# A change to a kernel

A Trainium2 kernel in raw Bass. Each change is traced through the code before it is run; then its result is given, and at the end why.

## The inputs

From the reference program:

~~~python
D_MODEL = 1024
BATCH = 1
SEQ = 256
DEPTH = 1
DEC_BATCH = 8
DEC_SEQ = 1
PAST_LEN = 1024
PAGE_SIZE = 128
H_A = 8
DH_A = 64
Q_BLOCK = 128
FORGET_BIAS = 7.0
H_B = 4
DK_B = 64
DV_B = 128
GLA_RANK = 16
GLA_TAU = 16.0
GLA_CHUNK = 64
N_EXPERTS = 32
TOP_K = 4
D_FF = 1024
SWIGLU_LIMIT = 7.0
SWIGLU_ALPHA = 1.702
MOE_BLOCK = 128
RMS_EPS = 1e-6
W_A = H_A * DH_A
WK_B = H_B * DK_B
WV_B = H_B * DV_B
IN_SIZES = (W_A, W_A, W_A, H_A, WK_B, WK_B, WV_B, WV_B, GLA_RANK, D_MODEL, D_MODEL)
D_IN = sum(IN_SIZES)
kernel_name = "fox_gla_parallel_moe_adaln_step"
_drawn_inputs = setup_inputs
def setup_inputs(seed: int = 0) -> dict:
    key = jax.random.key(seed)
    ks = jax.random.split(key, 40)
    n_pages = PAST_LEN // PAGE_SIZE
    n_phys = (DEC_BATCH * n_pages * 5) // 4
    f32 = jnp.float32
    def nrm(k, shape, scale):
        return jax.random.normal(k, shape, f32) * scale
    L = DEPTH
    d = D_MODEL
    inputs = {
        "x_prompt": nrm(ks[0], (BATCH, SEQ, d), 1.0),
        "x_sample": nrm(ks[1], (DEC_BATCH, DEC_SEQ, d), 1.0),
        "c_prompt": nrm(ks[2], (BATCH, d), 1.0),
        "c_sample": nrm(ks[3], (DEC_BATCH, d), 1.0),
        "cache_k": nrm(ks[4], (L, n_phys, PAGE_SIZE, H_A, DH_A), 1.0),
        "cache_v": nrm(ks[5], (L, n_phys, PAGE_SIZE, H_A, DH_A), 1.0),
        "cache_logf": jax.nn.log_sigmoid(FORGET_BIAS + nrm(ks[6], (L, n_phys, PAGE_SIZE, H_A), 1.0)),
        "state_gla": nrm(ks[7], (L, DEC_BATCH, H_B, DK_B, DV_B), 0.5),
        "page_table": jax.random.permutation(ks[8], n_phys)[:DEC_BATCH * n_pages]
                          .reshape(DEC_BATCH, n_pages).astype(jnp.int32),
        "g_mix": 1.0 + nrm(ks[9], (L, d), 0.01),
        "g_ffn": 1.0 + nrm(ks[10], (L, d), 0.01),
        "g_final": 1.0 + nrm(ks[11], (d,), 0.01),
        "w_ada": nrm(ks[12], (L, d, 6 * d), 0.5 * d ** -0.5),
        "b_ada": nrm(ks[13], (L, 6 * d), 0.01),
        "w_in": nrm(ks[14], (L, d, D_IN), d ** -0.5),
        "b_f": FORGET_BIAS + nrm(ks[15], (L, H_A), 0.5),
        "w_alpha": nrm(ks[16], (L, GLA_RANK, WK_B), GLA_RANK ** -0.5),
        "b_alpha": nrm(ks[17], (L, WK_B), 0.5),
        "g_gla": 1.0 + nrm(ks[18], (L, WV_B), 0.01),
        "w_branch": nrm(ks[19], (L, W_A + WV_B, d), W_A ** -0.5),
        "w_o": nrm(ks[20], (L, d, d), d ** -0.5),
        "w_router": nrm(ks[21], (L, d, N_EXPERTS), d ** -0.5),
        "b_router": nrm(ks[22], (L, N_EXPERTS), 0.01),
        "w_gu": nrm(ks[23], (L, N_EXPERTS, d, 2 * D_FF), d ** -0.5),
        "b_gu": nrm(ks[24], (L, N_EXPERTS, 2 * D_FF), 0.01),
        "w_d": nrm(ks[25], (L, N_EXPERTS, D_FF, d), D_FF ** -0.5),
        "b_d": nrm(ks[26], (L, N_EXPERTS, d), 0.01),
    }
    return inputs
def setup_inputs(seed=0):
    import zlib
    import numpy as np
    out = dict(_drawn_inputs(seed))
    spreads = {}
    factors = {'cache_k': 6.706,
     'cache_v': 5.467,
     'cache_logf': 200.0,
     'g_mix': 3.969,
     'g_ffn': 13.88,
     'g_final': 187.055,
     'g_gla': 30.05,
     'b_router': 24.821,
     'b_gu': 100.561,
     'b_d': 200.0}
    for name, (base, spread) in spreads.items():
        noise = np.random.default_rng([zlib.crc32(name.encode()), seed]).standard_normal(out[name].shape)
        drawn = base * np.exp(spread * noise) if base else spread * noise
        out[name] = __import__('jax').numpy.asarray(drawn.astype(out[name].dtype))
    for name, factor in factors.items():
        out[name] = (out[name] * factor).astype(out[name].dtype)
    return out
~~~

## The kernel

This version passes the check below. Parts that the changes do not touch are left out, as marked.

~~~python
from contextlib import ExitStack
import concourse.bass as bass
import numpy as np
from concourse import mybir
F32 = mybir.dt.float32
I32 = mybir.dt.int32
U32 = mybir.dt.uint32
ALU = mybir.AluOpType
ACT = mybir.ActivationFunctionType
AX_X = mybir.AxisListType.X
P = 128
D = 1024
KT = D // P
TP = 256
NS = 8
T = TP + NS
HA, DH = 8, 64
WA = HA * DH
HB, DK, DV = 4, 64, 128
CH = 64
NCH = TP // CH
# ... lines 22 to 27 left out
MAX_ROUNDS = -(-TP // PCAP)
# ... lines 29 to 33 left out
EXP_CLAMP = 80.0
QA, KA, VA, FA = 0, 512, 1024, 1536
# ... lines 36 to 44 stand in the diff
       "rb": (RB, 512), "ga0": (GA, 512), "ga1": (GA + 512, 512), "gb0": (GB, 512), "gb1": (GB + 512, 512)}
SLOTS = 6
SLOT = 512 * KT
H2_BANKS = (0, 1, 6, 7)
LAST = ["gb1", "ada11", "wb0", "wb1", "wo0", "wo1"]
# ... lines 50 to 54 left out
def decoder_step(nc, x_prompt, x_sample, c_prompt, c_sample, cache_k, cache_v, cache_logf, state_gla,
# ... lines 56 to 59 left out
    with ExitStack() as ctx:
# ... lines 61 to 64 left out
        ps = ctx.enter_context(nc.psum_tensor("ps", [P, 8, 512], F32))
        ring = sb("ring", [P, SLOTS, SLOT])
        ident = sb("ident", [P, P])
        ones = sb("ones", [P, P])
        before = sb("before", [P, P])
        after = sb("after", [P, P])
# ... lines 71 to 85 left out
        zone = sb("zone", [P, 10560])
        k_tok = sb("k_tok", [P, 3, WA])
        v_tok = sb("v_tok", [P, 2, WA])
# ... lines 89 to 97 left out
        def part(base, rows, off, *dims):
            n = int(np.prod(dims))
            ap = base[rows, off:off + n]
            if len(dims) == 2:
                return ap.rearrange("p (a b) -> p a b", b=dims[1])
            if len(dims) == 3:
                return ap.rearrange("p (a b c) -> p a b c", b=dims[1], c=dims[2])
            return ap
        ALLP = slice(0, P)
        q_dram = nc.dram_tensor("q_dram", [NS, WA], F32).ap()
        vb_dram = nc.dram_tensor("vb_dram", [NS, HB * DV], F32).ap()
        qT = part(zone, ALLP, 0, 4, T)
        kT = part(zone, ALLP, 1056, 4, T)
# ... lines 111 to 133 left out
        q_first = tok[:, :, :].rearrange("p a (b c) -> p (a b) c", c=WA)
# ... lines 135 to 173 left out
        def tiny(rows, *dims):
            off = at[0]
# ... lines 176 to 186 left out
        qk_new = tiny(P, HA, NS)
# ... lines 188 to 215 left out
        vector_full, vector_free = sem("vector_full"), sem("vector_free")
# ... lines 217 to 219 left out
        def sig(name):
            if name not in named:
                named[name] = sem("s_" + name)
            return named[name]
        v_index, a_index, q_index = {}, {}, {}
# ... lines 225 to 227 left out
        for item in ITEMS:
# ... lines 229 to 262 left out
        def _(pe):
# ... lines 264 to 268 left out
            def vector_filled(ins, name):
                ins.then_inc(vector_full, 1)
                v_index[name] = len(v_index) + 1
            def scalar_bank(ahead=0):
                n = len(a_index) + ahead
                if n >= 2:
                    pe.wait_ge(scalar_free, n - 1)
                return ps[:, n % 2, :]
            def scalar_filled(ins, name):
                ins.then_inc(scalar_full, 1)
                a_index[name] = len(a_index) + 1
            def from_vector(name):
                pe.wait_ge(vector_free, v_index[name])
            def from_scalar(name):
                pe.wait_ge(scalar_free, a_index[name])
# ... lines 284 to 292 left out
            pe.wait_ge(sig("ident"), 1)
# ... lines 294 to 307 left out
            def modulate(first, bank, n_parts):
                for n in n_parts:
                    item = f"ada{first + n}"
                    arrived(pe, item)
                    w = slot_ap(item)[:, 0:4096].rearrange("p (k c) -> p k c", k=2)
                    for kk in range(2):
                        for q in range(4):
                            ins = pe.matmul(bank[32 * q:32 * q + 32, :], cT[:, 2 * n + kk, :],
                                            w[:, kk, q * 512:(q + 1) * 512], start=(n == 0 and kk == 0),
                                            stop=(n == 3 and kk == 1), skip_group_check=True)
                    if n < 3:
                        release(ins, item)
                    else:
                        ins.then_inc(sig(f"mod{first // 4}_full"), 1)
                        freed[item] = (sig(f"mod{first // 4}_full"), 1)
            def turn_modulation(n):
                pe.wait_ge(sig(f"mod{n}_rows"), 1)
                bank = vector_bank()
                for j in range(4):
                    ins = transpose(bank[:, j * P:(j + 1) * P], mod_rows[:, j * P:(j + 1) * P])
                vector_filled(ins, f"modT{n}")
            from_vector("cT")
            modulate(0, ps[:, 5, :], range(2))
# ... lines 331 to 336 left out
            modulate(0, ps[:, 5, :], range(2, 4))
            turn_modulation(0)
            def project(item, col, width, name, last=False, free=True):
# ... lines 340 to 348 left out
                if last and free:
                    freed[item] = (scalar_full, len(a_index))
            def tiles(item, first, name, numbers, free=True):
                for i in numbers:
                    project(item, WIN[item][0] + first + i * P, P, f"{name}{i}",
                            last=(first + (i + 1) * P == WIN[item][1]), free=free)
            arrived(pe, "qa")
            tiles("qa", 0, "q", range(2))
            pe.wait_ge(sig("qa_second"), 16)
# ... lines 358 to 373 stand in the diff
            w_alr = thin[:, KT * HA:KT * 24].rearrange("p (k c) -> p k c", k=KT)
            for k in range(KT):
                pe.matmul(bank[0:HA, 0:T], w_f[:, k, :], hT[:, k, :], start=(k == 0), stop=(k == KT - 1),
                          skip_group_check=True)
# ... lines 378 to 384 stand in the diff
            pe.wait_ge(sig("small_loads"), 32)
            for i in range(2):
# ... lines 387 to 396 stand in the diff
                ins = transpose(bank[:, h * 64:(h + 1) * 64], lf_rows[:, h:h + HA * (PAGE - 1) + 1:HA])
            vector_filled(ins, "past_lf")
            def to_tokens(name, src, t):
                from_scalar(f"{name}3")
# ... lines 401 to 405 left out
            arrived(pe, "fqk")
            tiles("fqk", 0, "qb", [0])
            to_tokens("k", kT, 0)
            tiles("fqk", 0, "qb", [1])
            to_tokens("k", kT, 1)
# ... lines 411 to 417 left out
            pe.wait_ge(sig("qk_new"), 1)
            bank = vector_bank()
            pe.matmul(bank[:, 0:HA * NS], ones[:, :], qk_new.rearrange("p a b -> p (a b)"), start=True, stop=True)
# ... lines 421 to 423 left out
            tiles("fqk", 256, "kb", [0])
            to_tokens("k", kT, 2)
# ... lines 426 to 430 left out
            tiles("fqk", 256, "kb", [1])
# ... lines 432 to 435 left out
            arrived(pe, "vb")
            tiles("vb", 0, "vb", [0])
            to_tokens("v", vT, 1)
            tiles("vb", 0, "vb", [1])
            to_tokens("v", vT, 2)
            tiles("vb", 0, "vb", range(2, 4))
            arrived(pe, "rb")
            tiles("rb", 0, "rb", [0])
            from_scalar("vb3")
            bank = vector_bank()
            for h in range(HB):
                ins = transpose(bank[0:NS, h * DV:(h + 1) * DV], vbT[:, h, TP:T])
            vector_filled(ins, "vb_rows")
            tiles("rb", 0, "rb", range(1, 4))
            def pair_scores(i):
                banks = [vector_bank(), vector_bank(ahead=1)]
                last = [None, None]
                for t in range(2):
                    c0, n = (0, P) if t == 0 else (P, 2 * P)
                    for f in range(2):
                        half = slice(64 * f, 64 * f + 64)
                        pe.matmul(banks[f][:, c0:c0 + n], qT[half, i, t * P:(t + 1) * P], kT[half, i, 0:n],
                                  start=True, stop=False)
                    for f in range(2):
                        half, row = slice(64 * f, 64 * f + 64), 64 * f + 2 * i + f
# ... lines 461 to 471 left out
            def head_values(h):
                from_scalar(f"turned{h}")
                if h % 2 == 0:
                    pv_bank[0] = vector_bank()
                half = slice(64 * (h % 2), 64 * (h % 2) + 64)
                out = pv_bank[0][half, :]
# ... lines 478 to 486 left out
            gate_tiles = [(item, m) for item in ("ga0", "ga1", "gb0", "gb1") for m in range(4)]
            def gate_tile():
                item, m = gate_tiles.pop(0)
                if m == 0:
                    arrived(pe, item)
                project(item, WIN[item][0] + m * P, P, f"{item}_{m}", last=(m == 3))
            def cached_values(i):
# ... lines 494 to 496 left out
                v = slot_ap(item)[:, 0:PAGES * WA].rearrange("p (j c) -> p j c", j=PAGES)
# ... lines 498 to 509 left out
            from_scalar("v_tok2")
            for _ in range(4):
                gate_tile()
            for s in range(11):
# ... lines 514 to 523 left out
                if s == 5:
                    pe.wait_ge(sig("dec_probs"), 1)
                    bank = vector_bank()
                    vector_filled(pe.matmul(bank[:, :], ones[:, :], dec_scores[:, :, :].rearrange("p a b -> p (a b)"),
                                            start=True, stop=True), "dec_sums")
# ... lines 529 to 542 stand in the diff
                for c in (2 * c2, 2 * c2 + 1):
                    for h in range(HB):
                        i, other = h // 2, 64 - 64 * (h % 2)
                        c0 = (c % 2) * 256 + i * DV
                        ins = pe.matmul(bank[other:other + 64, c0:c0 + DV], vbT[:, h, c * CH:(c + 1) * CH],
                                        ident[:, :], start=True, stop=True)
# ... lines 549 to 551 left out
            for i in range(2):
                banks, last = [vector_bank(), vector_bank(ahead=1)], [None, None]
                for c in range(NCH):
                    for f in range(2):
                        half, other = slice(64 * f, 64 * f + 64), slice(64 - 64 * f, 128 - 64 * f)
                        last[f] = pe.matmul(banks[f][other, c * CH:(c + 1) * CH], e_k[half, i * NCH + c, :],
                                            e_q[half, i * NCH + c, :], start=True, stop=True)
# ... lines 559 to 562 left out
            for i in range(2):
                for c in range(NCH):
                    for f in range(2):
                        half, other = slice(64 * f, 64 * f + 64), slice(64 - 64 * f, 128 - 64 * f)
                        c0 = (i * NCH + c) * 64
                        last[f] = pe.matmul(banks[f][other, c0:c0 + 64], al_d[half, i * NCH + c, :],
                                            ident[half, 64 * f:64 * f + 64], start=True, stop=True)
# ... lines 570 to 572 left out
            gate_tile()
            from_scalar("kd_tok1")
            for i in range(2):
                banks, last = [vector_bank(), vector_bank(ahead=1)], [None, None]
                for c in range(NCH):
                    for f in range(2):
                        half, other = slice(64 * f, 64 * f + 64), slice(64 - 64 * f, 128 - 64 * f)
                        last[f] = pe.matmul(banks[f][half, c * DV:(c + 1) * DV], kd_tok[other, i, c, :],
# ... lines 581 to 585 left out
            def gla_output(h):
                other = slice(64 - 64 * (h % 2), 128 - 64 * (h % 2))
# ... lines 588 to 598 left out
            gate_tile()
            pe.wait_ge(sig("state_new"), 1)
            state = slot_ap("state")[:, 0:NS * 2 * DV].rearrange("p (b i v) -> p b i v", b=NS, i=2)
            bank = vector_bank()
            out = bank[:, 0:64].rearrange("p (i f b) -> p i f b", i=2, f=2, b=16)[:, :, :, 0:NS]
            for b in range(NS):
                for i in range(2):
                    ins = pe.matmul(out[:, i, :, b], state[:, b, i, :], qb_new[:, i, b, :],
                                    start=True, stop=True)
# ... lines 608 to 613 stand in the diff
                vector_filled(pe.matmul(bank[:, 0:T], ones[:, :], ob_sq[:, h, :], start=True, stop=True),
# ... lines 615 to 623 stand in the diff
            wb = [slot_ap(f"wb{n}")[:, 0:4096].rearrange("p (k c) -> p k c", k=4) for n in range(2)]
            for m in range(KT):
# ... lines 626 to 633 left out
                if m == 0:
                    turn_modulation(2)
                if m == 4:
# ... lines 637 to 639 left out
                    for k in range(KT):
                        pe.matmul(bank[:, 0:NE], modT[:, 24 + k, 0:1].to_broadcast([P, P]), w_r[:, k, :],
# ... lines 642 to 646 left out
            freed["wb0"] = freed["wb1"] = (vector_full, len(v_index))
            pe.wait_ge(sig("mixed"), 1)
            arrived(pe, "wo0")
            arrived(pe, "wo1")
# ... lines 651 to 661 left out
            def token_squares(sq, last):
# ... lines 663 to 665 left out
                return pe.matmul(ps[:, 5, 99:99 + NS], ones[:, :], sq[:, TP:T],
# ... lines 667 to 675 left out
            freed["wo0"] = freed["wo1"] = (vector_full, len(v_index))
# ... lines 677 to 688 left out
            pe.wait_ge(scalar_free, len(a_index))
# ... lines 690 to 702 left out
            pe.wait_ge(vector_free, len(v_index))
# ... lines 704 to 889 left out
        def _(act):
# ... lines 891 to 904 left out
            def take(name):
                act.wait_ge(scalar_full, a_index[name])
                return ps[:, (a_index[name] - 1) % 2, :]
            def copy_out(dst, name, rows=P, cols=T, func=ACT.Copy, scale=1.0):
                bank = take(name)
                src = bank[0:rows, 0:cols]
                if len(dst.shape) == 3:
                    src = src.rearrange("p (a b) -> p a b", b=dst.shape[2])
                nc.scalar.activation(dst, src, func, scale=scale).then_inc(scalar_free, 1)
# ... lines 914 to 927 left out
            act.wait_ge(sig("x_var"), 1)
            nc.scalar.activation(rstd, rstd, ACT.Sqrt).then_inc(sig("x_rms"), 1)
# ... lines 930 to 936 stand in the diff
            for k in range(1, KT, 2):
                nc.scalar.activation(hT[:, k, 0:TP], hT[:, k, 0:TP], ACT.Identity, bias=modT[:, k, 0:1],
# ... lines 939 to 947 stand in the diff
                copy_out(vT[:, i, :], f"v{i}")
            log1p_exp(al_nabs, "al_nabs", "al_log")
            copy_out(vT[:, 3, :], "v3")
            def token_rows(name, t):
                dst = k_tok if name == "k" else v_tok
                out = dst[:, t, :] if t < 2 else k_new_rows if name == "k" else v_new_rows
                copy_out(out, f"{name}_tok{t}", rows=TOK_TILES[t][1], cols=512)
            copy_out(qbT[:, 0, :], "qb0", scale=DK ** -0.5)
            token_rows("k", 0)
            copy_out(qbT[:, 1, :], "qb1", scale=DK ** -0.5)
            token_rows("k", 1)
            copy_out(kbT[:, 0, :], "kb0")
            token_rows("k", 2)
            copy_out(kbT[:, 1, :], "kb1")
            token_rows("v", 0)
            copy_out(vbT[:, 0, :], "vb0")
            token_rows("v", 1)
            copy_out(vbT[:, 1, :], "vb1")
# ... lines 966 to 975 left out
            for i in range(2, 4):
                copy_out(vbT[:, i, :], f"vb{i}")
            for i in range(4):
                copy_out(rbT[:, i, :], f"rb{i}", func=ACT.Silu)
# ... lines 980 to 987 left out
            def head_turned(h):
                if h >= 2 and h % 2 == 0:
                    act.wait_ge(sig("pv_even"), h // 2)
                if h >= 2 and h % 2 == 1:
                    act.wait_ge(vector_full, v_index[f"o{h // 2 - 1}"])
                copy_out(attn[:, 2 + h % 2, :], f"turned{h}", cols=3 * P)
            gate_names = [f"{item}_{m}" for item in ("ga0", "ga1", "gb0", "gb1") for m in range(4)]
            def take_gates(n, func=ACT.Sigmoid):
                for _ in range(n):
                    name = gate_names.pop(0)
                    m = 4 * int(name[2]) + int(name[4])
                    copy_out(gaT[m] if name[1] == "a" else gbT[:, m, :], name, func=func)
            act.wait_ge(sig("stored_early"), 16 * 6)
            take_gates(4)
            for s in range(HA + 1):
# ... lines 1003 to 1007 left out
                if s == 4:
# ... lines 1009 to 1021 stand in the diff
                    other = slice(64 - 64 * f, 128 - 64 * f)
# ... lines 1023 to 1027 left out
            for f in range(2):
                other = slice(64 - 64 * f, 128 - 64 * f)
# ... lines 1030 to 1038 stand in the diff
                    act.wait_ge(sig(x_ready), k + 1)
                    nc.scalar.activation(sq_zone[:, k, :], xT[:, k, :], ACT.Square).then_inc(sig(sq_ready), 1)
# ... lines 1041 to 1071 left out
            def sigmoid(q, par):
                act.wait_ge(sig("gate_ready"), q * 2 + (par + 1))
                nc.scalar.activation(sig_v, gate_v, ACT.Sigmoid, scale=ALPHA).then_inc(sig("sig_ready"), 1)
# ... lines 1075 to 1120 left out
            act.wait_ge(vector_free, v_index["x2_ss"])
# ... lines 1122 to 1126 left out
        def _(dve):
# ... lines 1128 to 1132 left out
            def take(name):
                dve.wait_ge(vector_full, v_index[name])
                return ps[:, 2 + (v_index[name] - 1) % 3, :]
            def give(ins, name, then_read=False):
                ins.then_inc(vector_free, 1)
                if then_read:
                    dve.wait_ge(vector_free, v_index[name])
            V = nc.vector
            vec = {name: vecT[:, r0:r0 + n] for name, (r0, n) in VEC_ROWS.items()}
            def across(ap, n):
                return ap.unsqueeze(2).to_broadcast([ap.shape[0], ap.shape[1], n])
            V.memset(ssq, 1.0).then_inc(sig("ssq_ones"), 1)
            V.memset(qk_new, 0.0)
# ... lines 1146 to 1157 left out
            dve.wait_ge(sig("ident"), 1)
            V.tensor_reduce(head_of_row, ident[:, :].rearrange("p (q h) -> p h q", h=32)[:, 0:HA, :], AX_X, ALU.add)
            for t in range(3):
                ins = V.tensor_scalar(rstd_diag[:, t, :], ident[:, :], rstd[:, t:t + 1], None, ALU.mult)
            ins.then_inc(sig("rstd_diag"), 1)
            def modulation(n):
                bank = take(f"modT{n}")
                b = vec["b_ada"][:, 16 * n:16 * n + 16].rearrange("p (q j) -> p q j", j=4)
                give(V.tensor_tensor(modT[:, 16 * n:16 * n + 16, :].rearrange("p (q j) c -> p q j c", j=4),
                                     bank.rearrange("p (j q c) -> p q j c", j=4, q=4)[:, :, :, 0:9],
                                     b.unsqueeze(3).to_broadcast([P, 4, 4, 9]), ALU.add),
                     f"modT{n}", then_read=True)
# ... lines 1170 to 1172 left out
            modulation(0)
# ... lines 1174 to 1176 left out
            chain(V.tensor_tensor(hT[:, :, TP:T], hT[:, :, TP:T], gain1[:, :, 1:9], ALU.mult))
            chain(V.tensor_tensor(hT[:, :, TP:T], hT[:, :, TP:T], modT[:, 0:KT, 1:9], ALU.add))
            for k in range(0, KT, 2):
                V.tensor_scalar(hT[:, k, 0:TP], hT[:, k, 0:TP], gain1[:, k, 0:1], modT[:, k, 0:1], ALU.mult,
                                ALU.add).then_inc(sig("h_even"), 1)
# ... lines 1182 to 1188 stand in the diff
                kc = slot_ap(f"K{b}")[:, part_no * n * WA:(part_no + 1) * n * WA]\
                    .rearrange("p (j c) -> p j c", c=WA)
                q_row = q_first[:, b, :] if b < 6 else q_last[:, b - 6, :]
                chain(V.tensor_tensor(kc, kc, q_row.unsqueeze(1).to_broadcast([P, n, WA]), ALU.mult))
                V.tensor_reduce(dec_scores[:, b:HA * NS:NS, part_no * n:(part_no + 1) * n]
                                .rearrange("p h j -> p j h"),
# ... lines 1195 to 1206 stand in the diff
                V.tensor_copy(alrT, bank[32:48, 0:T]).then_inc(sig("alrT"), 1)
                give(V.tensor_scalar(fT, bank[0:HA, 0:T], b_f_col[:, 0:1], None, ALU.add), "falr", then_read=True)
# ... lines 1209 to 1211 left out
            def forget_end():
                dve.wait_ge(sig("f_log"), 1)
                chain(V.tensor_tensor(fT, fT, f_nabs, ALU.subtract))
                chain(V.tensor_tensor_scan(neg_cum[0:HA, 0:TP], ones[0:HA, 0:1].to_broadcast([HA, TP]), fT[:, 0:TP],
                                           0.0, ALU.mult, ALU.subtract))
                V.tensor_copy(neg_cum[64:64 + HA, 0:TP], neg_cum[0:HA, 0:TP])
                V.tensor_tensor(f_diag, across(ident[0:HA, 0:HA], NS),
                                fT[:, TP:T].unsqueeze(1).to_broadcast([HA, HA, NS]), ALU.mult)\
# ... lines 1220 to 1227 left out
            def decay_sums():
                dve.wait_ge(sig("al_log"), 1)
                chain(V.tensor_tensor(al_x, al_x, al_nabs, ALU.subtract))
                V.tensor_scalar(la_new, al_x[:, :, TP:T], 1.0 / TAU, None, ALU.mult).then_inc(sig("la_new"), 1)
                chain(V.tensor_scalar(e_q.rearrange("p (i c) t -> p i (c t)", i=2), al_x[:, :, 0:TP], 1.0 / TAU, None,
# ... lines 1233 to 1236 left out
                chain(V.tensor_tensor(al_d, al_b, al_b[:, :, CH // 2 - 1:CH // 2].to_broadcast([P, 2 * NCH, CH]),
                                      ALU.subtract))
                V.tensor_scalar(al_d, al_d, EXP_CLAMP, -EXP_CLAMP, ALU.min, ALU.max).then_inc(sig("al_d"), 1)
            qb_p = qbT[:, :, 0:TP].rearrange("p i (c t) -> p i c t", t=CH)
            kb_p = kbT[:, :, 0:TP].rearrange("p i (c t) -> p i c t", t=CH)
            def by_tile(ap):
                return ap.rearrange("p (i c) t -> p i c t", i=2)
            def decayed_rows():
                dve.wait_ge(scalar_free, a_index["kb1"])
# ... lines 1246 to 1248 left out
                V.tensor_tensor(al_d, al_b[:, :, CH - 1:CH].to_broadcast([P, 2 * NCH, CH]), al_b, ALU.subtract)\
                    .then_inc(sig("al_rest"), 1)
            def state_queries():
                dve.wait_ge(sig("al_exp"), 3)
                chain(V.memset(moving, 0.0))
                for f in range(2):
                    half = slice(64 * f, 64 * f + 64)
                    ins = V.tensor_tensor(moving[half, f:HB:2, :].rearrange("p i (c t) -> p i c t", t=CH),
                                          by_tile(e_b[half, :, :]), qb_p[half, :, :, :], ALU.mult)
# ... lines 1258 to 1260 left out
                V.tensor_tensor(by_tile(al_d), by_tile(al_d), kb_p, ALU.mult).then_inc(sig("kd"), 1)
            keys_half(0, 0)
# ... lines 1263 to 1271 stand in the diff
            dve.wait_ge(keys_used, 2 * 2)
            give(V.tensor_copy(past_lf, take("past_lf")[:, :].rearrange("p (a j) -> p a j", j=PAGES)), "past_lf",
# ... lines 1274 to 1290 left out
            give(V.tensor_tensor(past_bias, take("in_page_suffix")[:, :].rearrange("p (a j) -> p a j", j=PAGES),
                                 f_new.rearrange("p h b -> p (h b)").unsqueeze(2).to_broadcast([P, HA * NS, PAGES]),
# ... lines 1293 to 1318 left out
            def head_mask(h):
                bank = take(f"scores{h}")
                if h >= 2:
                    dve.wait_ge(scalar_full, a_index[f"turned{h - 2}"])
# ... lines 1323 to 1351 left out
            for s in range(10):
                if s < HA:
                    head_mask(s)
                if s == 1:
                    bank = take("dec_maxT")
                    give(V.tensor_reduce(dec_m, bank[0:64, 0:P], AX_X, ALU.max), "dec_maxT", then_read=True)
                    V.tensor_scalar(dec_diag, ident[0:64, 0:64], dec_m, None, ALU.mult).then_inc(sig("dec_diag"), 1)
# ... lines 1359 to 1365 left out
                if s == 5:
# ... lines 1367 to 1373 left out
                    for f in range(2):
                        half = slice(64 * f, 64 * f + 64)
# ... lines 1376 to 1389 left out
            for i in range(2):
                for f in range(2):
                    other = slice(64 - 64 * f, 128 - 64 * f)
                    bank = take(f"A{i}{f}")
                    give(V.copy_predicated(moving[other, 2 * i + f, :].rearrange("p (c t) -> p c t", t=CH),
                                           keep_s_le_t[other, :].bitcast(U32).unsqueeze(1).to_broadcast([CH, NCH, CH]),
                                           bank[other, 0:TP].rearrange("p (c t) -> p c t", t=CH)), f"A{i}{f}")
            add_values(0)
            for i in range(2):
                kv = [take(f"kv{i}{f}") for f in range(2)]
                for c in range(NCH):
                    for f in range(2):
                        half, h = slice(64 * f, 64 * f + 64), 2 * i + f
                        new = stack[half, c + 1, h, :] if c < NCH - 1 else gla_S[half, NCH - 1, i, :]
                        if c == 0:
                            ins = V.tensor_copy(new, kv[f][half, 0:DV])
                        else:
                            ins = V.scalar_tensor_tensor(out=new, in0=stack[half, c, h, :],
                                                         scalar=e_b[half, i * NCH + c, CH - 1:CH],
                                                         in1=kv[f][half, c * DV:(c + 1) * DV], op0=ALU.mult, op1=ALU.add)
# ... lines 1410 to 1413 left out
            dve.wait_ge(vector_free, v_index["kv11"])
            state = slot_ap("state")[:, 0:NS * 2 * DV].rearrange("p (b i v) -> p b i v", b=NS, i=2)
            arrived(dve, "state")
            dve.wait_ge(sig("a_new"), 1)
            chain(V.tensor_tensor(state, state, la_new.rearrange("p i b -> p b i").unsqueeze(3)
                                  .to_broadcast([P, NS, 2, DV]), ALU.mult))
            for f in range(2):
                half = slice(64 * f, 64 * f + 64)
                ins = V.tensor_copy(qb_new[half, :, :, f], qbT[half, :, TP:T])
            dve.wait_ge(sig("v_all"), 32)
            v_all = slot_ap("state")[:, NS * 2 * DV:2 * NS * 2 * DV].rearrange("p (b i v) -> p b i v", b=NS, i=2)
            chain(V.tensor_tensor(v_all, v_all, kbT[:, :, TP:T].rearrange("p i b -> p b i").unsqueeze(3)
                                  .to_broadcast([P, NS, 2, DV]), ALU.mult))
            V.tensor_tensor(state, state, v_all, ALU.add).then_inc(sig("state_new"), 1)
            mask_values(1)
            for h in range(HB):
                give(V.tensor_copy(obT[:, h, 0:TP], take(f"ob{h}")[:, 0:TP]), f"ob{h}")
# ... lines 1431 to 1433 left out
            for f in range(2):
                half = slice(64 * f, 64 * f + 64)
                ins = V.tensor_tensor(oT[half, :, TP:T], o_new[half, :, :], inv4[half, :, f, :], ALU.mult)
            ins.then_inc(sig("oT"), 1)
            bank = take("ob_new")
            give(V.tensor_copy(obT[:, :, TP:T], bank[:, 0:64].rearrange("p (h b) -> p h b", h=4)[:, :, 0:NS]),
# ... lines 1440 to 1446 left out
            chain(V.tensor_tensor(obT, obT, ob_rs, ALU.mult))
            for h in range(HB):
# ... lines 1449 to 1454 stand in the diff
                give(V.tensor_tensor(gbT[:, m, :], take(f"y1_{m}")[:, 0:T], gbT[:, m, :], ALU.mult), f"y1_{m}",
                     then_read=True)
                ins = V.tensor_tensor(hT[:, m, :], hT[:, m, :], gbT[:, m, :], ALU.add)
                if m == 0:
                    modulation(2)
# ... lines 1460 to 1462 left out
                    V.tensor_tensor(wr_gain, w_r, gain2[:, :, 0:1].to_broadcast([P, KT, NE]), ALU.mult)\
# ... lines 1464 to 1473 left out
            def set_rows(q):
                V.tensor_copy(expert_row, ident[:, bass.ds(q * 4, 4)].unsqueeze(2).to_broadcast([P, 4, CAP]))\
                    .then_inc(sig("rows_ready"), 1)
            set_rows(0)
            for m in range(KT):
# ... lines 1479 to 1487 left out
                V.tensor_tensor(tmp, branch[:, TP:T], modT[:, gate, 1:9], ALU.mult)
                give(V.scalar_tensor_tensor(out=xT[:, m, 0:TP], in0=branch[:, 0:TP], scalar=modT[:, gate, 0:1],
                                            in1=xT[:, m, 0:TP], op0=ALU.mult, op1=ALU.add), f"out{m}",
                     then_read=True)
                V.tensor_tensor(xT[:, m, TP:T], xT[:, m, TP:T], tmp, ALU.add).then_inc(sig("x1"), 1)
                dve.wait_ge(sig("x1"), m + 1)
                V.tensor_tensor(xs_gain[:, m, :], xT[:, m, TP:T], gain2[:, m, 1:9], ALU.mult)\
# ... lines 1495 to 1509 left out
            chain(V.tensor_copy(keys8[:, :, 4:8], top8[:, :, 0:1].to_broadcast([P, 3, 4])))
# ... lines 1511 to 1627 left out
            for m in range(KT):
                V.scalar_tensor_tensor(out=xT[:, m, 0:TP], in0=acc[:, m, 0:TP], scalar=modT[:, 40 + m, 0:1],
                                       in1=xT[:, m, 0:TP], op0=ALU.mult, op1=ALU.add).then_inc(sig("x2"), 1)
# ... lines 1631 to 1638 left out
        def _(sp):
# ... lines 1640 to 1642 left out
            def load(item):
                earlier = slot_before(item)
                if item[0] not in "KV" and earlier is not None:
                    sp.wait_ge(*freed[earlier])
                    if earlier == "state":
# ... lines 1648 to 1657 left out
                elif item == "qa":
# ... lines 1659 to 1662 left out
                elif item in WIN:
# ... lines 1664 to 1667 left out
                elif item[0] in "KV":
# ... lines 1669 to 1673 left out
                elif item == "state":
# ... lines 1675 to 1685 left out
            for item in ITEMS:
                load(item)
                if item == "ada0":
# ... lines 1689 to 1692 left out
                if item == "K0":
                    w_in_rows = w_in[0].rearrange("(k p) c -> p k c", p=P)
# ... lines 1695 to 1701 stand in the diff
                                               (v_tok, v_new_rows, v_prompt, v_sample)):
                        store(d_p[0, 0].rearrange("(t p) h d -> p t (h d)", p=P), src[:, 0:2, :])
# ... lines 1704 to 1746 left out
            for g in range(2):
                cols = slice(g * 512, (g + 1) * 512)
                sp.wait_ge(scalar_free, a_index[f"y_tok1{g}"])
                sp.dma_start(y_prompt[0].rearrange("(t p) d -> p t d", p=P)[:, :, cols], tok[:, 0:2, cols])\
                    .then_inc(sig("stored"), 16)
                sp.wait_ge(scalar_free, a_index[f"y_tok2{g}"])
                sp.dma_start(y_sample.rearrange("b s d -> (b s) d")[:, cols], tok[0:NS, 2, cols])\
# ... lines 1754 to 1757 left out
        def _(pool):
            nc.gpsimd.memset(ident[:, :], 0.0).then_inc(gstep, 1)
# ... lines 1760 to 1763 left out
            nc.gpsimd.affine_select(out=ident[:, :], in_=ident[:, :], compare_op=ALU.not_equal, fill=1.0,
                                    base=0, pattern=[[-1, P]], channel_multiplier=1).then_inc(sig("ident"), 1)
# ... lines 1766 to 1783 left out
            arrived(pool, "ka")
            second_half("K0")
# ... lines 1786 to 1792 stand in the diff
                second_half(f"K{b}")
            pool.wait_ge(vector_free, v_index["vb_rows"])
# ... lines 1795 to 1798 left out
            arrived(pool, "state")
            for f in range(2):
                nc.gpsimd.dma_start(
                    slot_ap("state")[64 * f:64 * f + 64, NS * 2 * DV:2 * NS * 2 * DV]
# ... lines 1803 to 1808 left out
            nc.gpsimd.dma_start(gla_sample[0].rearrange("b (i f) k v -> (f k) (b i) v", f=2),
                                slot_ap("state")[:, 0:NS * 2 * DV].rearrange("p (a v) -> p a v", v=DV))\
                .then_inc(sig("state_stored"), 16)
            pool.wait_ge(vector_free, v_index["kv11"])
# ... lines 1813 to 1815 left out
            pool.wait_ge(vector_free, v_index[f"ob{HB - 1}"])
# ... lines 1817 to 1828 left out
_OUTS = [(1, TP, D), (NS, 1, D), (1, 1, TP, HA, DH), (1, 1, TP, HA, DH), (1, 1, TP, HA), (1, 1, HB, DK, DV),
# ... lines 1830 to 1844 left out
~~~

## The check

Each version is built for the chip and then run in the instruction-level simulator with its race detector on. The run must end, and the outputs must be finite and agree with the reference within bounds. A version can fail by a data race, a semaphore race, a deadlock, NaN or inf, wrong values, a read of memory that it has not written, or a refusal by the build. The simulator fills memory that was never written with NaN and refuses most reads of bytes that still belong to an earlier tile. The race detector takes semaphore waits and drains, with what follows from them, as order. Queue order serves between TensorE's matmuls and transposes, except in the row-tile case below; on another engine it does not order a compute instruction's write after an earlier compute instruction's read, whatever the distance. It also counts as data races, when nothing orders them, two engines on one PSUM bank and 32-partition quadrant, reads included; two matmuls from different row tiles of one tiling mode into one bank and quadrant; and two Pool instructions in which different Q7 cores both read or both write the same 16 partitions, the cores being counted from each operand's start partition. A wait on an engine's compute instruction covers its earlier compute instructions. Most reads of SBUF or PSUM bytes last written under another tensor's name are refused, padding included.

## Change 1, to the kernel above

~~~diff
--- before.py
+++ after.py
@@ -36,9 +36,9 @@
 QB, KB, VB = 1544, 1800, 2056
 RB, ALR, GA, GB = 2568, 3080, 3096, 4120
 TOK_TILES = [(0, 128), (128, 128), (256, 8)]
-RING = ("ada0:0 ada1:1 ada2:2 ada3:3 qa:4 ka:5 ada4:0 ada5:1 K0:2 ada6:3 va:4 K1:0 ada7:1 fqk:5 K2:3 K3:2 vb:1 K4:4 "
-        "rb:0 K5:3 K6:5 K7:2 ga0:4 ga1:1 V0:3 V1:0 V2:5 V3:2 state:4 V4:3 V5:0 V6:5 V7:2 gb0:1 gb1:3 ada8:0 ada9:5 "
-        "ada10:2 ada11:4 wb0:1 wb1:0 wo0:5 wo1:2")
+RING = ("ada0:0 ada1:1 ada2:2 ada3:3 qa:4 ka:5 K0:0 va:1 K1:2 fqk:3 K2:4 K3:0 vb:5 K4:2 rb:1 K5:4 K6:3 ga0:0 K7:5 "
+        "ga1:2 ada4:4 ada5:1 ada6:3 V0:0 V1:5 V2:4 V3:1 state:3 gb0:0 V4:5 V5:4 V6:1 V7:2 ada7:5 gb1:4 ada8:1 ada9:2 "
+        "ada10:3 ada11:5 wb0:0 wb1:1 wo0:2 wo1:3")
 ITEMS = [pair.split(":")[0] for pair in RING.split()]
 SLOT_OF = {pair.split(":")[0]: int(pair.split(":")[1]) for pair in RING.split()}
 WIN = {"qa": (QA, 512), "ka": (KA, 512), "va": (VA, 512), "fqk": (QB, 512), "vb": (VB, 512),
@@ -358,16 +358,18 @@
             tiles("qa", 0, "q", range(2, 4))
             arrived(pe, "ka")
             tiles("ka", 0, "k", [0])
+            from_scalar("q3")
+            for b in range(2):
+                bank = scalar_bank()
+                for i in range(4):
+                    ins = pe.matmul(bank[:, i * P:(i + 1) * P], qT[:, i, TP + b:TP + b + 1].to_broadcast([P, P]),
+                                    ident[:, :], start=True, stop=True)
+                scalar_filled(ins, f"q_all_{b}")
             bank = vector_bank()
-            from_scalar("q3")
             for i in range(4):
                 ins = transpose(bank[0:NS, i * P:(i + 1) * P], qT[:, i, TP:T])
             vector_filled(ins, "q_rows")
             tiles("ka", 0, "k", [1])
-            modulate(4, ps[:, 7, :], [0])
-            tiles("ka", 0, "k", [2])
-            modulate(4, ps[:, 7, :], [1])
-            tiles("ka", 0, "k", [3])
             pe.wait_ge(sig("thin_columns"), 32)
             bank = vector_bank()
             w_f = thin[:, 0:KT * HA].rearrange("p (k c) -> p k c", k=KT)
@@ -378,7 +380,8 @@
                 ins = pe.matmul(bank[32:48, 0:T], w_alr[:, k, :], hT[:, k, :], start=(k == 0), stop=(k == KT - 1),
                                 skip_group_check=True)
             vector_filled(ins, "falr")
-            modulate(4, ps[:, 7, :], [2])
+            tiles("ka", 0, "k", [2])
+            tiles("ka", 0, "k", [3])
             arrived(pe, "va")
             tiles("va", 0, "v", [0])
             pe.wait_ge(sig("alrT"), 1)
@@ -387,10 +390,7 @@
                 bank = vector_bank()
                 vector_filled(pe.matmul(bank[:, 0:T], w_alpha_sb[32:48, i * P:(i + 1) * P], alrT[:, :],
                                         start=True, stop=True), f"alpha{i}")
-            modulate(4, ps[:, 7, :], [3])
-            tiles("va", 0, "v", range(1, 3))
-            turn_modulation(1)
-            tiles("va", 0, "v", [3])
+            tiles("va", 0, "v", range(1, 4))
             pe.wait_ge(sig("lf_rows"), 16)
             bank = vector_bank()
             for h in range(HA):
@@ -529,14 +529,17 @@
                     pe.wait_ge(sig("values_cleared"), 1)
                 if s in (0, 2):
                     gate_tile()
+                elif s in (1, 3, 4):
+                    modulate(4, ps[:, 7, :], [{1: 0, 3: 1, 4: 2}[s]])
                 elif 5 <= s < 9:
                     cached_values(s - 5)
+                if s in (7, 8):
+                    gate_tile()
                 if 1 <= s <= HA:
                     head_turn(s - 1)
                 if s % 2 == 1 and 3 <= s < HA + 3:
                     head_values(s - 3)
                     head_values(s - 2)
-            gate_tile()
             pe.wait_ge(sig("vb_tok_free"), 1)
             for c2 in range(2):
                 bank = scalar_bank()
@@ -608,6 +611,7 @@
             vector_filled(ins, "ob_new")
             freed["state"] = (vector_full, len(v_index))
             gate_tile()
+            modulate(4, ps[:, 7, :], [3])
             pe.wait_ge(sig("ob_sq"), 1)
             for h in range(HB):
                 bank = vector_bank()
@@ -615,9 +619,13 @@
                               f"ob_ss{h}")
             gate_tile()
             gate_tile()
-            for n in range(4):
-                gate_tile()
-                modulate(8, ps[:, 7, :], [n])
+            turn_modulation(1)
+            gate_tile()
+            modulate(8, ps[:, 7, :], [0])
+            gate_tile()
+            modulate(8, ps[:, 7, :], [1, 2])
+            gate_tile()
+            modulate(8, ps[:, 7, :], [3])
             arrived(pe, "wb0")
             arrived(pe, "wb1")
             pe.wait_ge(sig("oT"), 1)
@@ -930,7 +938,7 @@
             def take_rows(n, bank_no):
                 act.wait_ge(sig(f"mod{n}_full"), 1)
                 if n:
-                    act.wait_ge(vector_full, v_index["modT0" if n == 1 else "o_past1"])
+                    act.wait_ge(vector_full, v_index["o_past1" if n == 1 else "modT1"])
                 nc.scalar.activation(mod_rows, ps[:, bank_no, :], ACT.Copy).then_inc(sig(f"mod{n}_rows"), 1)
             take_rows(0, 5)
             act.wait_ge(sig("gain1"), 1)
@@ -939,9 +947,11 @@
                                      scale=gain1[:, k, 0:1]).then_inc(sig("h_odd"), 1)
             for i in range(4):
                 copy_out(qT[:, i, :], f"q{i}", scale=SCALE)
-            for i in range(4):
+            copy_out(kT[:, 0, :], "k0")
+            for b in range(2):
+                copy_out(q_first[:, b, :], f"q_all_{b}", cols=WA)
+            for i in range(1, 4):
                 copy_out(kT[:, i, :], f"k{i}")
-            take_rows(1, 7)
             copy_out(vT[:, 0, :], "v0")
             log1p_exp(f_nabs, "f_nabs", "f_log")
             for i in range(1, 3):
@@ -1009,13 +1019,13 @@
                     act.wait_ge(sig("dec_shift"), 1)
                     nc.scalar.activation(dec_scores[:, :, :], dec_scores[:, :, :], ACT.Exp)
                     nc.scalar.activation(s_new, s_new, ACT.Exp).then_inc(sig("dec_probs"), 1)
-                if s in (0, 2):
+                if s in (0, 2, 7, 8):
                     take_gates(1, func=ACT.Copy)
                 if s:
                     head_turned(s - 1)
-            take_gates(1)
-            late = part(zone, ALLP, 6336, 2 * T)
-            nc.scalar.activation(late, late, ACT.Sigmoid)
+            for off in (6336, 1056):
+                late = part(zone, ALLP, off, 2 * T)
+                nc.scalar.activation(late, late, ACT.Sigmoid)
             for c2 in range(2):
                 bank = take(f"vb_tok{c2}")
                 for f in range(2):
@@ -1030,9 +1040,10 @@
                 nc.scalar.activation(kd_tok[other, :, :, :].rearrange("p i c k -> p (i c k)"), take(f"kd_tok{f}")[other, :],
                                      ACT.Copy).then_inc(scalar_free, 1)
             take_gates(3)
+            take_rows(1, 7)
             act.wait_ge(vector_free, v_index[f"ob_ss{HB - 1}"])
             nc.scalar.activation(ob_rs, ob_rs, ACT.Sqrt).then_inc(sig("ob_rms"), 1)
-            take_gates(6)
+            take_gates(5)
             take_rows(2, 7)
             def squares(x_ready, sq_ready):
                 for k in range(KT):
@@ -1182,7 +1193,10 @@
             def keys_half(b, part_no):
                 if part_no == 0:
                     arrived(dve, f"K{b}")
-                    dve.wait_ge(sig(f"q_all{b // 2}"), 16)
+                    if b < 2:
+                        dve.wait_ge(scalar_free, a_index[f"q_all_{b}"])
+                    else:
+                        dve.wait_ge(sig(f"q_all{b // 2}"), 16)
                 else:
                     dve.wait_ge(sig(f"second_half_K{b}"), 16 * (PAGES // 2))
                 n = PAGES // 2
@@ -1195,12 +1209,13 @@
                                 kc.rearrange("p j (h d) -> p j h d", d=DH), AX_X, ALU.add)\
                     .then_inc(keys_used, 1)
             give(V.tensor_copy(q_rows, take("q_rows")[0:NS, :]), "q_rows")
-            dve.wait_ge(scalar_free, a_index["k3"])
-            qk = qk_new.rearrange("p (i f) b -> p i f b", f=2)
-            for f in range(2):
-                half = slice(64 * f, 64 * f + 64)
-                ins = V.tensor_tensor(qk[half, :, f, :], qT[half, :, TP:T], kT[half, :, TP:T], ALU.mult)
-            ins.then_inc(sig("qk_new"), 1)
+            def new_products():
+                dve.wait_ge(scalar_free, a_index["k3"])
+                qk = qk_new.rearrange("p (i f) b -> p i f b", f=2)
+                for f in range(2):
+                    half = slice(64 * f, 64 * f + 64)
+                    ins = V.tensor_tensor(qk[half, :, f, :], qT[half, :, TP:T], kT[half, :, TP:T], ALU.mult)
+                ins.then_inc(sig("qk_new"), 1)
             def forget_begin():
                 dve.wait_ge(sig("small_loads"), 32)
                 bank = take("falr")
@@ -1263,9 +1278,9 @@
             keys_half(0, 1)
             forget_begin()
             keys_half(1, 0)
+            new_products()
             decay_begin()
             forget_end()
-            modulation(1)
             keys_half(1, 1)
             decay_sums()
             keys_half(2, 0)
@@ -1449,6 +1464,7 @@
                 ins = V.scalar_tensor_tensor(out=obT[:, h, :], in0=obT[:, h, :], scalar=vec["g_gla"][:, h:h + 1],
                                              in1=rbT[:, h, :], op0=ALU.mult, op1=ALU.mult)
             ins.then_inc(sig("gla_done"), 1)
+            modulation(1)
             dve.wait_ge(scalar_free, a_index["gb1_3"])
             for m in range(KT):
                 give(V.tensor_tensor(hT[:, m, :], take(f"y0_{m}")[:, 0:T], gaT[m], ALU.mult), f"y0_{m}")
@@ -1695,7 +1711,7 @@
                     for col, n, at in ((FA, HA, 0), (ALR, 16, HA * KT)):
                         sp.dma_start(thin[:, at:at + KT * n].rearrange("p (k c) -> p k c", k=KT),
                                      w_in_rows[:, :, col:col + n]).then_inc(sig("thin_columns"), 16)
-                if item == "K7":
+                if item == "ga0":
                     sp.wait_ge(vector_free, v_index["f_tok"])
                     sp.wait_ge(scalar_free, a_index["v_tok2"])
                     for src, new, d_p, d_s in ((k_tok, k_new_rows, k_prompt, k_sample),
@@ -1786,7 +1802,7 @@
             pool.wait_ge(vector_free, v_index["q_rows"])
             nc.gpsimd.dma_start(q_dram, q_rows).then_inc(sig("q_stored"), 16)
             pool.wait_ge(sig("q_stored"), 16)
-            for n in range(4):
+            for n in range(1, 4):
                 nc.gpsimd.dma_start(q_first[:, 2 * n:2 * n + 2, :] if n < 3 else q_last,
                                     q_dram[2 * n:2 * n + 2, :].partition_broadcast(P)).then_inc(sig(f"q_all{n}"), 16)
             for b in range(1, NS):
~~~

### Trace

1. Hunks in order.
   - RING: new order and slots for `ring`.
   - PE early: `q_all_0/1` in scalar banks; `modulate(4)` leaves the K/V phase; `falr` moves before `k2`.
   - PE loop: `modulate(4)` parts 0, 1, 2 at s = 1, 3, 4 in bank 7; gate tiles added at s = 7, 8, and the one after the loop removed.
   - PE tail: part 3 after `ob_new`, `turn_modulation(1)` after two gates, `modulate(8)` regrouped.
   - ACT: `take_rows` waits changed; copies into `q_first` rows 0 and 1; raw gate copies at s = 7, 8; Sigmoid over zone 6336 and 1056; `take_rows(1,7)` later; 6 gates become 5.
   - DVE: `keys_half` waits on `scalar_free` for b < 2; `new_products` and `modulation(1)` move.
   - SP: stores keyed on `ga0`. Pool: broadcasts for n = 1..3 only.

2. Ring. Slot successions: 0: ada0, K0, K3, ga0, V0, gb0, wb0. 1: ada1, va, rb, ada5, V3, V6, ada8, wb1. 2: ada2, K1, K4, ga1, V7, ada9, wo0. 3: ada3, fqk, K6, ada6, state, ada10, wo1. 4: qa, K2, K5, ada4, V2, V5, gb1. 5: ka, vb, K7, V1, V4, ada7, ada11. Their last items are exactly the six in `LAST`. All slots are below 6.

3. Can V7 deadlock with ga1? V7 needs slot 2, freed when ga1_3 completes at s = 8, after `cached_values(3)`. If each call took two V items, this would be circular. The line `v = slot_ap(item)[:, 0:PAGES * WA]` stands at function-body depth, not in a nested loop, so one call takes one item; calls s = 5..8 take four. The remaining calls are left out. The printed lines give no cycle. V2 waits for ada4 (s = 1), V3 for ada5 (s = 3), state for ada6 (s = 4), gb0 for V0 (s = 5), and each is met before its first printed use.

4. Is the query broadcast right? Stationary is qT[:, i, TP+b] repeated to [128,128], moving is ident, so out[m,n] = qT[n]: the scaled query on every partition. Four 128-column groups fill 512 fp32, one bank; each is a single matmul with `start=True`, so clearing the neighbours' bits costs nothing. `from_scalar("q3")` waits for the ACT writes of all four tiles. Fills: q0..q3 are 1..4, k0 is 5, q_all_0 is 6 (bank 1), q_all_1 is 7 (bank 0), k1 is 8. ACT takes them in the same order, and (6-1)%2 = 1 agrees. DVE waits for 6 and 7 before reading rows 0 and 1. Pool now writes only rows from 2 upward. This part is sound.

5. Does moving `new_products` block anyone? DVE: q_rows, K0 halves, falr, K1 half, then the products, which wait for k3. PE issues k3 before va, and asks for `qk_new` only after `to_tokens("k", kT, 1)`. K1 in slot 2 follows ada2, whose use is over. No cycle appears in the printed lines.

6. Stores: SP waits for `f_tok` and `v_tok2` after issuing ga0 and before K7. `v_tok2` needs vb, loaded earlier. DVE's place for `f_tok` is left out, so nothing is concluded against it. ACT's `stored_early` needs the stores issued; here they are issued before K7, which fits.

7. Bank 7 and mod_rows. Part 0 starts the group, part 3 ends it with `mod1_full`; ACT reads bank 7 after that; PE waits for `mod1_rows` in `turn_modulation(1)` before `modulate(8, ..., [0])` writes bank 7. `take_rows(2)` waits for `modT1` on vector_full, which covers the transposes that read `mod_rows`. The bank used by `cached_values` is left out.

8. Gate counts. PE: 4 + 2 + 2 + 1 + 1 + 1 + 2 + 3 = 16. ACT: 4 + 4 + 3 + 5 = 16. The order at s = 7 and 8 matches on both sides: gate, then turn. DVE takes modT1 after the ob_ss banks and before y0, as PE fills them.

9. Late Sigmoid. Gates 4 and 5 are stored raw at s = 0, 2, gates 6 and 7 at s = 7, 8. The second `late` is zone 1056..1584, two tiles, which lies on kT[0] and kT[1]. The exact place of `gaT[6]` and `gaT[7]` is left out, but raw copies finished by this Sigmoid only make sense if they lie there. The last readers of kT[0] and kT[1] are the first pairs' scores, issued well before.

10. What orders the raw copy of ga1_3 before that Sigmoid, both on ACT? Let ga1_3 be scalar fill g. ACT runs, in sequence:
   - s = 8: `take_gates(1, func=ACT.Copy)` waits scalar_full >= g, writes gaT[7], adds 1 to scalar_free (making g).
   - `head_turned(7)`: waits vector_full for `o2`, then scalar_full >= g+1.
   - Sigmoid on 6336, with no wait.
   - Sigmoid on 1056, reading and writing gaT[7], with no wait.
   Could the wait for turned7 carry the order through PE? PE's `scalar_bank()` for it has n = g and executes `pe.wait_ge(scalar_free, n - 1)`, which is g-1: ga1_2 and turned6 are covered, fill g is not. `o2` is issued at PE s = 7 through `head_values(4)` and `head_values(5)`, before ga1_3. Neither proves that the copy of ga1_3 has landed.

11. The same question for the others: gate 6 is fill g-2, inside g-1, so it is ordered. Gates 4 and 5 are far older and ordered by the same chain. Before the change the late range held only gates 4 and 5, and a `take_gates(1)` stood in front. The new block put the last raw copy one turn from its reader and took that gate out. Could a left-out line close it? ACT's lines between the copy and the Sigmoid are all printed: `if s: head_turned(s - 1)` and then the `for off` loop. PE's `head_turn` body is left out; a wait there for fill g would be beyond the two-bank rule, and nothing printed shows one.

12. Does queue order serve? ScalarE's queue is FIFO, but the Trainium skill's VectorE page says a same-engine read-after-write wants a semaphore, and it measured an ACT output read stale by the next ACT op. Here one turn copy and one Sigmoid intervene, so silicon might well give good data, but the detector counts waits and drains, and none covers this pair.

13. Weighing: ring, counts, bank 7 and query broadcast hold up as printed. The uncovered pair is ga1_3's Copy into the zone against the in-place Sigmoid at 1056, present on every schedule, since no wait after the copy reaches scalar_free g. The forecast is a data race on ACT. The remaining doubt lies in the hidden `head_turn` and the hidden address of `gaT[7]`.

Verdict before the run: it fails with a data race (chance of passing: 27 in 100).

### Result

The version failed with a data race.

~~~text
RaceCondition: Single-core race (core 0)
READ(zone) without proper synchronization with prior op WRITE(zone) which is Activation instruction #96, but this READ is only synchronized with Activation instructions through #95.
Prior Instruction I-4122 : ACT Activation wait:S[scalar_full]>=47 out=[dt.float32@zone_set+1320:[[10560, 128], [1, 264]]] in=[dt.float32@ps_set:[[4096, 128], [1, 264]], 0, 1, 0] func=ActivationFunctionType.Copy  update:S[scalar_free]++1
Current Instruction I-4127 : ACT Activation out=[dt.float32@zone_set+1056:[[10560, 128], [1, 528]]] in=[dt.float32@zone_set+1056:[[10560, 128], [1, 528]], 0, 1, 0] func=ActivationFunctionType.Sigmoid 
~~~

## Trying a fix

Step 10 found this fault. I-4122 is the `ga1_3` copy, fill 47, writing zone 1320; I-4127 is the Sigmoid over 1056 to 1583, ordered only through #95, not #96. The repair supplies a wait on `scalar_free` reaching that fill before the late Sigmoids.

~~~diff
--- before.py
+++ after.py
@@ -1024,4 +1024,5 @@
                 if s:
                     head_turned(s - 1)
+            act.wait_ge(scalar_free, a_index["ga1_3"])
             for off in (6336, 1056):
                 late = part(zone, ALLP, off, 2 * T)
~~~

The wait reaches 47, the count raised by the copy into 1320, so both raw copies into the second range are ordered before the Sigmoid. The copy stands earlier in ACT's own order, so no cycle arises, and no count changes. The later increment by `turned7` follows the counted ones, as with other waits on `scalar_free`. The main risk is a second fault hidden by the first, likely in the moved bank 7 group or the ring tail. Chance of passing: 77 in 100.

The patched version passed the check.

The run confirms that a wait for `ga1_3` orders the copy before the Sigmoid at 1056; the patched version was not run on a chip. The patch cures the fault and keeps the change whole. Standing before the loop, it also holds the Sigmoid at 6336, which does not touch this copy's bytes. A wait between the two Sigmoids would serve too (not run). The feared second fault did not show.

## Why change 1 failed

The rule, from the check's text and the message, is that queue order on ACT does not order a write before a later read of the same bytes; a wait or an explicit drain must cover the write. In the passing kernel the late range was only 6336, filled by the copies at s = 0 and 2. Later fills' two-bank waits covered those.

Harm on a chip is unclear: the skill page calls for a semaphore on same-engine read-after-write, but measured stale reads only between neighbours and found that one intervening VectorE op removed them. Here a turn copy and another Sigmoid intervene on ScalarE (not run).

The trace in hindsight. The forecast was right, and by the real cause, which step 10 decided. Step 12 puts a page more broadly than it reads: "measured an ACT output read stale by the next ACT op"; the measured ScalarE case is an accumulator output used as the next op's `scale` operand. The conclusion for the checker does not depend on it.

Step 9 placed `gaT[7]` by inference from left-out lines; the message confirms it at 1320 = 1056 + 264. Steps 10 and 11 left `head_turn` open; the message shows that it adds no wait reaching the copy. Steps 3, 5, 6 and 7 rested partly on left-out lines; the patched version's pass settles those doubts for the check.

To carry over. When a raw copy is moved close to an in-place operation on the same ScalarE queue, compute the highest completion count that the intervening waits prove: a two-bank rotation proves only the fill two before the one taken, so the fill just before it stays uncovered.
